# A change to a kernel

A Trainium2 kernel in raw Bass. Each change is traced through the code before it is run; then its result is given, and at the end why.

## The inputs

From the reference program:

~~~python
D_MODEL = 1024
BATCH = 1
SEQ = 512
DEPTH = 1
CHUNK = 64
LEFT_CHUNKS = 8
BAND = (LEFT_CHUNKS + 1) * CHUNK
Q_BLOCK = 128
MLA_HEADS = 8
MLA_Q_RANK = 256
MLA_KV_RANK = 128
MLA_NOPE = 64
MLA_ROPE = 32
MLA_QK = MLA_NOPE + MLA_ROPE
MLA_V = 64
ROPE_THETA = 10000.0
CA_HEADS = 8
CA_HEAD_DIM = 64
REL_CLIP = 128
D_MIX = MLA_HEADS * MLA_V + CA_HEADS * CA_HEAD_DIM
D_IN = MLA_Q_RANK + MLA_KV_RANK + MLA_ROPE + 3 * CA_HEADS * CA_HEAD_DIM
D_FF = 2816
CONV_WIDTH = 3
N_MOD = 6
EPS = 1e-6
NEG_INF = -1e30
PLE_DIM = 256
HEAD_DIM = 64
D_MIX_2 = D_MODEL
SB_HEADS = D_MIX_2 // 2 // HEAD_DIM
RET_HEADS = D_MIX_2 // 2 // HEAD_DIM
SB_WIDTH = SB_HEADS * HEAD_DIM
RET_WIDTH = RET_HEADS * HEAD_DIM
D_IN_2 = 3 * SB_WIDTH + 4 * RET_WIDTH
RET_CHUNK = 128
ROPE_BASE = 10000.0
N_EXPERTS = 32
TOP_K = 4
D_EXPERT = D_MODEL
SWIGLU_LIMIT = 7.0
SWIGLU_ALPHA = 1.702
MOE_BLOCK = 128
_drawn_inputs = setup_inputs
def setup_inputs(seed=0):
    out = dict(first_inputs(seed))
    for name, value in second_inputs(seed + 1).items():
        if name != "x":
            out[name + "_2"] = value
    return out
def setup_inputs(seed=0):
    import zlib
    import numpy as np
    out = dict(_drawn_inputs(seed))
    spreads = {}
    factors = {'g_q_latent': 5.261,
     'g_mla_q': 4.086,
     'g_mla_k': 5.913,
     'g_ca_q': 3.649,
     'g_ca_k': 4.397,
     'sb_q_gain_2': 4.136,
     'sb_k_gain_2': 4.453,
     'ret_q_gain_2': 3.098,
     'ret_k_gain_2': 3.193,
     'ret_gn_gain_2': 3.277,
     'ret_gn_bias_2': 8.282,
     'b_up_gate_2': 7.199,
     'b_down_2': 8.0,
     'g_ple_norm_2': 200.0,
     'b_router_2': 3.619}
    for name, (base, spread) in spreads.items():
        noise = np.random.default_rng([zlib.crc32(name.encode()), seed]).standard_normal(out[name].shape)
        drawn = base * np.exp(spread * noise) if base else spread * noise
        out[name] = __import__('jax').numpy.asarray(drawn.astype(out[name].dtype))
    for name, factor in factors.items():
        out[name] = (out[name] * factor).astype(out[name].dtype)
    return out
~~~

## The kernel

This version passes the check below. Parts that the changes do not touch are left out, as marked.

~~~python
import numpy as np
import concourse.bass as bass
from concourse import mybir
FP = mybir.dt.float32
BF = mybir.dt.bfloat16
FR = mybir.dt.float32r
I32 = mybir.dt.int32
U32 = mybir.dt.uint32
ALU = mybir.AluOpType
ACT = mybir.ActivationFunctionType
AX = mybir.AxisListType.X
P = 128
S = 512
NT = S // P
D = 1024
KT = D // P
# ... lines 17 to 26 left out
NE = 32
MAXSLOT = 50
TRASH = S
CW = 512
# ... lines 31 to 33 left out
HALVES = 2 * CHUNKS_E
SPLIT = list(range(HALVES))
# ... lines 36 to 41 stand in the diff
NV = VMK + 1
CWA = 2 * 2 * FB
VEC1, VEC2 = P, 256
VBA = VEC2 + 2 * FB
def constants():
    p = np.arange(P, dtype=np.float64)
    half1, half2 = ROPE // 2, HD // 2
    inv1 = 10000.0 ** (-np.arange(half1) / half1)
# ... lines 50 to 55 left out
    for par in range(2):
        for pair in range(H // 2):
            qdec[par * HD:(par + 1) * HD, pair] = np.exp(log_g[2 * pair + par] * (p + 1.0))[None]
            gch[par * HD:(par + 1) * HD, pair] = np.exp(log_g[2 * pair + par] * P)
    kdec = np.exp(log_g[None, :] * (P - 1 - p)[:, None])
    parts = [
        ("a", [("ident", np.eye(P)), ("inv1", np.tile(inv1, (P, 1))), ("inv2", np.tile(inv2, (P, 1)))]),
        ("b", [("strict", (p[None, :] < p[:, None]) * 1.0), ("negm", np.where(p[None, :] < p[:, None], 0.0, NEG)),
               ("dmat", dmat.reshape(P, -1)), ("qdec", qdec.reshape(P, -1)), ("kdec", kdec), ("gch", gch)]),
        ("c", [("tri", (p[:, None] <= p[None, :]) * 1.0), ("iota", np.tile(np.arange(S), (P, 1))),
# ... lines 66 to 72 stand in the diff
    for pack, entries in parts:
        start = at
# ... lines 75 to 79 left out
    return where, packs, np.concatenate(cols, axis=1).astype(np.float32)
def program(nc, g, out):
    where, packs, _ = constants()
    BASE = 16512
    KB = 1024
    names = [0]
    def at(off, shape, dt=FP, name=None):
        names[0] += 1
        return nc.alloc_sbuf_tensor_at(f"{name or 't'}_{names[0]}", shape, dt, offset=BASE + int(off))
# ... lines 89 to 95 left out
    C = [104 * KB]
    def take_C(shape, dt=FP, name=None):
        t = at(C[0], shape, dt, name)
        C[0] += -(-int(np.prod(shape[1:])) * 4 // 32) * 32
# ... lines 100 to 102 left out
    mod = take_C([P, 48], name="mod")
    stat = take_C([P, 96], name="stat")
# ... lines 105 to 110 stand in the diff
    den = take_C([P, 8], name="den")
    cvec = take_C([P, 8], name="cvec")
    eps = take_C([P, 1], name="eps")
    one = take_C([P, 1], name="one")
    qs = take_C([P, 1], name="qs")
    assert C[0] <= 112 * KB, C[0]
    R = 112 * KB
# ... lines 118 to 205 left out
    junk3 = at(R + 32 * KB, [P, D], name="junk3")
# ... lines 207 to 215 stand in the diff
    stage_at = [16 * KB, 24 * KB, 48 * KB, 56 * KB, 0, 8 * KB, 32 * KB, 40 * KB, 64 * KB, 72 * KB, 80 * KB, 88 * KB]
    stage = [at(o, [P, HALF], name=f"stage{i}") for i, o in enumerate(stage_at)]
    w_lo = [at(o, [P, HALF], FR, name=f"w_lo{i}") for i, o in enumerate(stage_at)]
# ... lines 219 to 225 left out
    el = [at(R + (72 + 2 * i) * KB, [P, CW], name=f"el{i}") for i in range(2)]
# ... lines 227 to 233 stand in the diff
    def cc(n):
        return conc[:, where[n][0]:where[n][0] + where[n][1]]
    T = [96 * KB]
    def take_T(shape, dt=FP, name=None):
        t = at(T[0], shape, dt, name)
        T[0] += -(-int(np.prod(shape[1:])) * (2 if dt == BF else 4) // 32) * 32
        return t
    logits = take_T([P, NT, NE], name="logits")
# ... lines 242 to 252 left out
    slot_f = take_T([P, MAXSLOT], name="slot_f")
# ... lines 254 to 259 left out
    place_at = take_T([P, NT * 4], name="place_at")
    slot_of = take_T([P, NT * 4], name="slot_of")
    row_of = take_T([P, NT * 4], name="row_of")
    empty = take_T([P, MAXSLOT], name="empty")
    idx_tab = take_T([P, MAXSLOT], name="idx_tab")
    picked = take_T([P, 3], name="picked")
    gates = take_T([P, MAXSLOT], name="gates")
    idx_f = take_T([P, 4], name="idx_f")
# ... lines 268 to 276 stand in the diff
    assert T[0] <= 104 * KB, T[0]
    bank = [nc.alloc_psum_tensor(f"bank{i}", [P, 512], FP) for i in range(8)]
# ... lines 279 to 286 left out
    def cols(w, c0, n, k0=0, kn=None):
        kn = kn or w.shape[0] // P
# ... lines 289 to 318 left out
        for j, (k0, kn) in enumerate(DK):
# ... lines 320 to 327 left out
    ND = len(chunks)
# ... lines 329 to 339 left out
    before = [max((j for j in range(i) if place[j] == place[i]), default=None) for i in range(ND)]
# ... lines 341 to 493 left out
    FU, TK = list(told), list(uses)
# ... lines 495 to 508 left out
    sem = nc.alloc_semaphore
# ... lines 510 to 520 left out
    bank_taken = [sem(f"bank_taken{i}") for i in range(8)]
# ... lines 522 to 525 left out
        "constants_set", "bias_windows", "conv_taps", "stick_q_gain", "top_values", "gate_exp"))
    s_con, s_vrow, s_c, s_pos, s_rows1, s_ext, s_biasr = (sem(n) for n in (
# ... lines 528 to 536 stand in the diff
    s_ms, s_rt, s_nrm = sem("head_mean_square"), sem("head_rms"), sem("head_normed")
    s_max, s_P, s_pv = sem("row_max"), sem("probs"), sem("pv_done")
    s_msk = sem("stick_masked")
    s_o = sem("attention_out")
    s_conv, s_cg, s_act, s_xr = sem("conv_done"), sem("gate_silu"), sem("mlp_act"), sem("x_updated")
# ... lines 542 to 554 stand in the diff
    s_bdn = sem("down_bias_in")
    s_back = [sem(f"sum_back{t}") for t in range(NT)]
    s_last, s_lhot = sem("last_rows"), sem("last_hot")
    s_out = sem("final_rows")
    s_held = sem("held")
# ... lines 560 to 570 left out
    UP_BANKS = ((0, 1), (2, 3))
# ... lines 572 to 574 left out
    UP_SHAPE = (len(UP_BANKS), 2 * D // len(UP_BANKS))
# ... lines 576 to 587 left out
    def taken(eng, label):
        b, n, m = bank_of[label]
        eng.wait_ge((late_taken if label in late else bank_taken)[b], n)
    def take(ins, label):
        ins.then_inc((late_taken if label in late else bank_taken)[bank_of[label][0]], 1)
# ... lines 593 to 601 left out
        return bass.AP(tensor=ap1d.tensor, offset=ap1d.offset, ap=[[0, parts], [1, n]])
# ... lines 603 to 628 left out
    def top_before(i, h):
        n = SPLIT.index(h)
        if isinstance(i, int):
            left = [(j, k) for j in range(i + 1) for k in SPLIT if (k < 8 or j) and (j, k) < (i, h) and top_of(k) == top_of(h)]
            return left[-1] if left else None
        return (i, SPLIT[n - TOPS]) if n >= TOPS else (i - 1, SPLIT[max(m for m in range(len(SPLIT)) if m % TOPS == n)])
    def slot_at(i):
        return slice(i, i + 1) if isinstance(i, int) else bass.ds(i, 1)
    def n_slots(eng):
        return eng.value_load(nb_i[0:1, 0:1], min_val=NE, max_val=47)
    with nc.Block() as block:
        @block.sync
        def _(sp):
# ... lines 642 to 646 left out
            def vectors():
# ... lines 648 to 650 left out
                for name, r0 in (("g_ca_q", VCQ), ("g_ca_k", VCK), ("sb_q_gain_2", VSQ), ("sb_k_gain_2", VSK)):
                    for half in range(2):
                        sp.dma_start(vrow[0][r0:r0 + 1, half * HD:(half + 1) * HD], v[name]).then_inc(s_vrow, 16)
# ... lines 654 to 687 left out
            for n, c in enumerate((2, 5)):
                src = v["b_ada"][0, c * D:(c + 1) * D]
                sp.dma_start(gbias[:, n, :], row_bcast(src, D)).then_inc(s_gb, 16)
# ... lines 691 to 695 left out
            sp.dma_start(conb[:, :], v["consts"][:, packs["b"][0]:packs["b"][0] + packs["b"][1]]).then_inc(s_conb, 16)
# ... lines 697 to 699 left out
            sp.dma_start(ptok[:, :, :], v["p_2"][0, 0].rearrange("(t p) n -> p t n", p=P)).then_inc(s_ptok, 16)
            load(number[("ple",)])
            full(sp, ("S", 2, 4 * H - 1))
            sp.dma_start(gnrow[:, 0, :], row_bcast(v["ret_gn_gain_2"][0, :], CW)).then_inc(s_gn, 16)
            sp.dma_start(gnrow[:, 1, :], row_bcast(v["ret_gn_bias_2"][0, :], CW)).then_inc(s_gn, 16)
# ... lines 705 to 708 left out
            full(sp, ("oT", 3, NT - 1))
            sp.dma_start(grow_f[:, :], row_bcast(v["g_ffn_norm_2"][0, :], D)).then_inc(s_grf, 16)
# ... lines 711 to 717 stand in the diff
                    src = v["w_down_2"][0, bass.ds(e, 1), k0:k0 + 2 * P, :].rearrange("e (k p) n -> p (e k) n", p=P)
                else:
                    n, k = divmod(h, UP_HALVES)
                    kn, wide = UP_SHAPE
                    src = v["w_up_gate_2"][0, bass.ds(e, 1), k * kn * P:(k + 1) * kn * P, n * wide:(n + 1) * wide]
                    src = src.rearrange("e (k p) n -> p (e k) n", p=P)
                sp.dma_start(stage[h][:, :].rearrange("p (k n) -> p k n", k=src.shape[1]), src).then_inc(stage_in[h], 16)
            for h in range(8):
                if h == 0:
                    full(sp, ("ple", NT - 1, 1))
                elif h == 2:
                    full(sp, ("wout2", 0, NT - 1))
                elif h == 4:
                    full(sp, ("wout2", 1, NT - 1))
                expert(h, 0, False)
            sp.wait_ge(s_acc, 16 * NT)
# ... lines 734 to 739 stand in the diff
                e, d = slot_reg(sp, i), slot_reg(sp, i - 1)
                for h in range(HALVES):
                    if h == 8:
# ... lines 743 to 748 stand in the diff
                expert(h, d, True)
            for j in range(4):
                h = GATES_AT + j
                half_done(sp, nb - 1, h)
                src = cols(w["w_ple_gate_2"], j // 2 * CW, CW, j % 2 * (KT // 2), KT // 2)
                sp.dma_start(stage[h][:, :].rearrange("p (k n) -> p k n", k=KT // 2), src).then_inc(stage_in[h], 16)
            half_done(sp, nb - 1, 11)
# ... lines 756 to 762 left out
        def _(pool):
# ... lines 764 to 810 left out
            def gather():
                pool.indirect_dma_start(out=rows[:, :], out_offset=None, in_=hn_d[:, :],
                                        in_offset=bass.IndirectOffsetOnAxis(ap=idx_in[:, 0:1], axis=0),
                                        bounds_check=S - 1, oob_is_err=False).then_inc(s_got, 16)
            def scatter():
                pool.indirect_dma_start(out=acc_d[:, :], out_offset=bass.IndirectOffsetOnAxis(ap=idx_out[:, 0:1], axis=0),
# ... lines 817 to 819 left out
                pool.wait_ge(bank_full[7], k + FU[7])
# ... lines 821 to 826 stand in the diff
                pool.nop().then_inc(s_held, 1)
            for t in range(NT):
                full(pool, ("wout2", 1, t))
            nc.gpsimd.memset(rows[:, :], 0.0).then_inc(s_rows0, 1)
            pool.wait_ge(s_rows0, 1)
            pool.wait_ge(s_idx, 1)
            gather()
            pool.wait_ge(s_tab, 1)
            pool.wait_ge(s_got, 16)
# ... lines 836 to 838 left out
            pool.wait_ge(s_got, 32)
            index(idx_in, 2, 2)
            rows_turned(2)
# ... lines 842 to 853 stand in the diff
                scatter()
            pool.wait_ge(s_got, nb * 16 + 32)
            pool.wait_ge(s_scat, nb * 16)
            pool.wait_ge(bank_full[4], nb + (FU[4] - 1))
            pool.nop().then_inc(s_held, 1)
# ... lines 859 to 861 left out
        def _(act_e):
# ... lines 863 to 898 left out
            def hT_hi(nz, t):
                taken(act_e, ("xT", nz, t, 1))
                taken(act_e, ("xT", nz, t, 0))
                dst = (hT_top[0], hTs[0])[nz]
                fn(dst[:, :, t * P:(t + 1) * P], hT[:, :, t * P:(t + 1) * P], ACT.Copy).then_inc(s_thi, 1)
            def top(label, *hs_):
                for h in hs_:
# ... lines 906 to 908 left out
                    src, _, dst, kn, n = half_cols(label, h)
# ... lines 910 to 962 left out
            def out_T(kind, t):
                label = ("oT", kind, t)
                cols_t = slice(t * P, (t + 1) * P)
                b = full(act_e, label)
                if kind == 0:
                    take(fn(hT[:, 4:8, cols_t], blk3(b[:, :]), ACT.Copy), label)
                else:
# ... lines 970 to 975 stand in the diff
            copy_out(modrow[0][:, :], ("ada", 0))
            b = full(act_e, ("vecs",))
            fn(vec[:, 8:NV], b[:, 8:NV], ACT.Copy)
            fn(vec[:, VEC1:VEC1 + CWA], b[:, VEC1:VEC1 + CWA], ACT.Copy)
            take(fn(vec[:, VEC2:VEC2 + 2 * FB + 48], b[:, VEC2:VEC2 + 2 * FB + 48], ACT.Copy), ("vecs",))
# ... lines 981 to 984 left out
            for j, (a, dst) in enumerate(zip(ang, (trig1, trig2))):
                act_e.wait_ge(s_ang, j + 1)
                fn(dst[:, :, :, :], a[:, :, :, :], ACT.Sin).then_inc(s_trig, 1)
# ... lines 988 to 1043 left out
            def while_attending(s):
                if 8 <= s < 12:
                    cols_t = slice((s - 8) * P, (s - 7) * P)
                    fn(hT_top[1][:, 4:8, cols_t], hT[:, 4:8, cols_t], ACT.Copy).then_inc(s_ohi, 1)
# ... lines 1048 to 1053 left out
            def up_hi(c, gv):
# ... lines 1055 to 1061 left out
                fn(u_hi[gv][:, :, :], up_half(c, gv), ACT.Copy).then_inc(s_uhi, 1)
            up_hi(0, 0)
            up_hi(0, 1)
            def act_hi(k):
# ... lines 1066 to 1068 left out
                fn(act_top[k][:, :], act[:, k, :], ACT.Copy).then_inc(s_ahi, 1)
# ... lines 1070 to 1098 left out
            def raw_hi(t):
                for j in range(2):
                    b = full(act_e, ("xT", 2, t, j))
                    fn(hT_top[2][:, 4 * j:4 * j + 4, t * P:(t + 1) * P], blk3(b[:, :]), ACT.Copy).then_inc(s_rawhi, 1)
# ... lines 1103 to 1168 left out
            def tiles_T(dst, k):
                for j, b in enumerate((6, 7)):
                    act_e.wait_ge(bank_full[b], k + FU[b])
                    fn(dst[0][:, 4 * j:4 * j + 4, :], blk3(bank[b][:, :]), ACT.Copy).then_inc(s_xhi, 1)
            def split_hi(i, *hs_):
                for h in hs_:
                    src = half_in(act_e, i, h)
                    last = top_before(i, h)
# ... lines 1177 to 1182 stand in the diff
            def glu_line(i, j):
                act_e.wait_ge(bank_full[2 + j], FU[2 + j] + 1 + i)
                fn(el[j][:, :], bank[2 + j][:, :], ACT.Identity, bias=one[:, 0:1]).then_inc(bank_taken[2 + j], 1)
# ... lines 1186 to 1188 left out
            def output(i, n, scattered=None):
# ... lines 1190 to 1193 left out
                act_e.nop().then_inc(s_held, 1)
                fn(ey[:, n * CW:(n + 1) * CW], bank[4 + n][:, :], ACT.Copy,
                   scale=gates[:, bass.ds(i, 1)]).then_inc(bank_taken[4 + n], 1)
# ... lines 1197 to 1201 left out
            def columns3(t):
                label = ("xT", 3, t, 0)
                b = full(act_e, label)
                take(fn(hT[:, 0:4, t * P:(t + 1) * P], blk3(b[:, :]), ACT.Copy), label)
            def scaled3(t):
# ... lines 1207 to 1209 left out
                    act_e.wait_ge(s_zd, 16)
                    act_e.wait_ge(s_scat, 16)
# ... lines 1212 to 1218 stand in the diff
            columns3(0)
            square3(2)
# ... lines 1221 to 1231 left out
            split_hi(0, 4)
            tiles_T(xeT, 1)
            split_hi(0, 5)
            take(fn(gatesT[:, :], full(act_e, ("gT",))[0:NE, :], ACT.Copy), ("gT",))
            act_e.wait_ge(s_slots, 1)
            glu_gate(0, 0)
            glu_gate(0, 1)
# ... lines 1239 to 1256 stand in the diff
            fn(stat[:, 95:96], eps[:, 0:1], ACT.Sqrt)
            def last_rows(n):
                if n == 0:
                    act_e.wait_ge(s_tab, 1)
                act_e.wait_ge(bank_full[4 + n], nb + FU[4 + n])
                act_e.nop().then_inc(s_held, 1)
                fn(ea[:, n * CW:(n + 1) * CW], bank[4 + n][:, :], ACT.Copy, scale=gates[:, bass.ds(nb - 1, 1)]).then_inc(s_last, 1)
            def gate_top(j):
# ... lines 1265 to 1269 left out
                fn(gate_hi[j][:, :], src[:, :], ACT.Copy).then_inc(s_top, 1)
# ... lines 1271 to 1275 left out
            def columns(t):
# ... lines 1277 to 1283 left out
                fn(hT_top[3][:, 0:4, cols_t], hT[:, 0:4, cols_t], ACT.Copy).then_inc(s_thi, 1)
                taken(act_e, ("xT", 4, t, 1))
                fn(hT_top[3][:, 4:8, cols_t], hT[:, 4:8, cols_t], ACT.Copy).then_inc(s_thi, 1)
# ... lines 1287 to 1312 left out
        def _(pe):
            mm = nc.tensor.matmul
            def acquire(label):
                b, n, m = bank_of[label]
                if n > 1:
                    pe.wait_ge((late_taken if label in late else bank_taken)[b], n - 1)
# ... lines 1319 to 1344 left out
            def project(chunk_label, label, hi, lo, nz=None, then=None, within=None):
                for h in range(2):
                    pe.wait_ge(s_low, half_no[chunk_label, h] + 1)
                    _, wl, wh, kn, n = half_cols(chunk_label, h)
# ... lines 1349 to 1420 left out
            pe.nop().then_inc(s_done, len(COUNTED))
# ... lines 1422 to 1483 left out
            def half(a, h, c0, n):
# ... lines 1485 to 1512 left out
            for c in range(FB // 2):
                for gv in range(2):
                    pe.wait_ge(s_ulo, 2 * c + gv + 1)
                    for b2 in range(2):
                        b = acquire(("up", c, b2, gv))
                        for k in range(KT):
                            wh, wl = (a[gv][:, k, b2 * P:(b2 + 1) * P] for a in (u_hi, u_lo))
# ... lines 1520 to 1534 left out
            for n in range(2):
                for j, (k0, kn) in enumerate(DK):
                    for h in range(2):
                        pe.wait_ge(s_low, half_no[("down", n, j), h] + 1)
                        _, wl, wh, kh, _ = half_cols(("down", n, j), h)
# ... lines 1540 to 1580 left out
            def ret_out(n):
# ... lines 1582 to 1586 left out
                for pair in range(H // 2):
                    if n:
                        mm(b[:, pair * P:(pair + 1) * P], rqdT[:, pair, n * P:(n + 1) * P], state[n - 1][:, pair, :], start=True, stop=False,
                           skip_group_check=True)
                    for h in (2 * pair, 2 * pair + 1):
                        ins = mm(b[:, h * HD:(h + 1) * HD], rS[n % 2][:, h, :], rv[:, n, h * HD:(h + 1) * HD], start=n == 0, stop=True,
                                 skip_group_check=True)
                publish(ins, ("rO", n))
            pe.wait_ge(s_ptok, 16)
# ... lines 1596 to 1652 left out
            pe.wait_ge(s_route, 1)
# ... lines 1654 to 1657 left out
            def gates_T():
                pe.wait_ge(s_route, 2)
# ... lines 1660 to 1663 left out
            def turn(src, k):
                for j, b in enumerate((6, 7)):
                    pe.wait_ge(bank_taken[b], k + TK[b])
# ... lines 1667 to 1669 left out
            def fill(lhs, banks, i, h, k0, first, last):
                hi, lo = lhs
                n = CW * len(banks)
                wh, wl = (a[:, :].rearrange("p (k n) -> p k n", n=n) for a in (w_hi[top_of(h)], w_lo[h]))
                kn = KT // 2 * CW // n
                at_ = {b: CW * j for j, b in enumerate(sorted(banks))}
                pe.wait_ge(s_hi, split_no(i, h))
                if last:
                    pe.wait_ge(s_lo, split_no(i, h))
# ... lines 1679 to 1698 stand in the diff
                    n, k = divmod(h, UP_HALVES)
                    banks = UP_BANKS[n]
# ... lines 1701 to 1711 stand in the diff
                    pe.wait_ge(bank_taken[b], k + TK[b])
                for b in (4, 5):
                    pe.wait_ge(bank_taken[b], TK[b] + i)
                for j in range(4):
                    fill(eaT, (4, 5), at_, h0 + j, 2 * j, j == 0, j == 3)
            def turn_ea(i, k):
                for j in range(2):
                    pe.wait_ge(bank_taken[j], TK[j] + 1 + i)
                turn(ea, k)
            def slot_table():
# ... lines 1722 to 1727 left out
            pe.wait_ge(s_pick, 1)
# ... lines 1729 to 1732 left out
            pe.wait_ge(s_got, 16)
# ... lines 1734 to 1738 left out
            pe.wait_ge(s_got, 32)
            turn(rows, 1)
            pe.wait_ge(s_done, len(COUNTED) + len([h for h in COUNTED if h < 8]))
            pe.nop().then_inc(s_done, len([h for h in COUNTED if h >= 8]))
            pe.wait_ge(s_slots, 1)
            nb = n_slots(pe)
            with pe.Fori(1, nb) as i:
# ... lines 1746 to 1748 left out
                pe.wait_ge(s_got, 16 * i + 32)
                turn(rows, 2 * i + 1)
                down(i - 1, i, 8, 2 * i + 1)
            def down_bias(t, n):
                b = acquire(("add", t, n))
                mm(b[:, :], gatesT[:, t * P:(t + 1) * P], bdn[:, n * CW:(n + 1) * CW], start=True, stop=False)
            def add_last(t):
                for n in range(2):
# ... lines 1757 to 1762 stand in the diff
                down_bias(t, 0)
            pe.wait_ge(bank_taken[3], nb + TK[3])
            down_bias(1, 1)
            turn_ea(nb - 1, 2 * nb)
            down_bias(0, 1)
            down(nb - 1, nb, 0, 2 * nb + 1)
# ... lines 1769 to 1785 left out
            def gate(t):
                for n in range(2):
                    b = acquire(("gate", t, n))
                    for k in range(KT):
# ... lines 1790 to 1793 left out
                        wh, wl = (a[:, k % 4 * CW:(k % 4 + 1) * CW] for a in (gate_hi[j], w_lo[GATES_AT + j]))
# ... lines 1795 to 1805 left out
        def _(dve):
            link = Chain(dve, chain_v)
            ve = nc.vector
            dve.nop().then_inc(s_lo, BEHIND)
            tt, ts, stt = ve.tensor_tensor, ve.tensor_scalar, ve.scalar_tensor_tensor
            def norm(nz, columns=None, then=None):
# ... lines 1812 to 1819 left out
                for t in range(NT):
# ... lines 1821 to 1825 left out
                    ts(rows_of(nz)[t % 2][:, :], x[:, t, :], stat[:, 40 + k:41 + k], None, ALU.mult).then_inc(s_xn, 1)
# ... lines 1827 to 1837 left out
            def hT_lo(nz, t):
                cols_t = slice(t * P, (t + 1) * P)
                hi, lo = ((hT_top[0], hT_low), (hTs[0], hTs[1]))[nz]
                dve.wait_ge(s_thi, nz * NT + t + 1)
                tt(lo[:, :, cols_t], hT[:, :, cols_t], hi[:, :, cols_t].bitcast(FP), ALU.subtract).then_inc(s_tlo, 1)
            def low(label, *hs_):
                for h in hs_:
                    dve.wait_ge(s_top, half_no[label, h] + 1)
                    src, dst, hi, kn, n = half_cols(label, h)
# ... lines 1847 to 1853 left out
            def out_low(kind, t):
                cols_t = slice(t * P, (t + 1) * P)
                dve.wait_ge(s_ohi, 4 * kind + t + 1)
                if kind == 0:
                    tt(hT_low[:, 4:8, cols_t], hT[:, 4:8, cols_t], hT_top[1][:, 4:8, cols_t].bitcast(FP), ALU.subtract).then_inc(s_olo, 1)
                    return
                label = ("oT", kind, t)
                k0 = {1: 0, 2: 0, 3: 4}[kind]
                hi = hT_top[1][:, 0:4, cols_t] if kind == 1 else out_top[kind - 2][:, :, cols_t]
# ... lines 1863 to 1896 left out
            def attention(kind, PR, PT, o, also=None):
                for s in range(4 * H + OT_LAG[kind] + 1):
                    if s < 4 * H:
# ... lines 1900 to 1902 left out
                        if kind == 0:
# ... lines 1904 to 1907 left out
                            lo = max(t - 1, 0) * P
# ... lines 1909 to 1913 left out
                        elif kind == 1:
# ... lines 1915 to 1917 left out
                            ts(c, c, hs[:, 3 * 32 + s:3 * 32 + s + 1], None, ALU.mult).then_inc(s_max, 1)
# ... lines 1919 to 2163 left out
            def act_lo(k):
                dve.wait_ge(s_ahi, k + 1)
                tt(act_low[:, k, :], act[:, k, :], act_top[k][:, :].bitcast(FP), ALU.subtract).then_inc(s_alo, 1)
            for i in range(FB + 1):
# ... lines 2168 to 2171 left out
                if i < FB:
# ... lines 2173 to 2186 left out
                    dve.nop().then_inc(s_taps, 1)
# ... lines 2188 to 2200 left out
            def raw_lo(t):
# ... lines 2202 to 2209 left out
                dve.nop().then_inc(s_tlo, 1)
# ... lines 2211 to 2217 left out
            dve.nop().then_inc(s_xn, NT)
# ... lines 2219 to 2222 left out
            dve.wait_ge(s_conb, 16)
# ... lines 2224 to 2294 left out
            def ret_var(n):
# ... lines 2296 to 2298 left out
                ts(st, st, 1.0 / HD, EPS, ALU.mult, ALU.add).then_inc(s_ms, 1)
# ... lines 2300 to 2318 left out
            dve.wait_ge(s_gn, 32)
            dve.wait_ge(s_sg, 1)
            ret_gate(0)
            for n in range(NT):
# ... lines 2323 to 2332 left out
                if n:
# ... lines 2334 to 2352 stand in the diff
                b = full(dve, label)
# ... lines 2354 to 2357 left out
                if n:
                    dve.nop().then_inc(s_xr, 1)
# ... lines 2360 to 2362 left out
            def split_lo(i, *hs_):
                for h in hs_:
                    dve.wait_ge(s_hi, split_no(i, h))
                    tt(w_lo[h][:, :], stage[h][:, :], w_hi[top_of(h)][:, :].bitcast(FP), ALU.subtract).then_inc(s_lo, 1)
            dve.wait_ge(s_conc, 16)
            ve.tensor_copy(found3[:, :, 0], cc("tok_high"))
# ... lines 2369 to 2375 stand in the diff
            dve.wait_ge(s_grf, 16)
# ... lines 2377 to 2406 left out
            dve.nop().then_inc(s_lT, 1)
# ... lines 2408 to 2416 left out
            tt(gate4[:, :, :], top8[:, :, 0:4], top8[:, :, 0:1].broadcast_to([P, NT, 4]), ALU.subtract).then_inc(s_top8, 1)
# ... lines 2418 to 2422 left out
            ve.tensor_reduce(chosen[:, :, :], eq4[:, :, :, :].rearrange("p t k e -> p t e k"), AX, ALU.max).then_inc(s_route, 1)
            def rest_T(dst, n):
                for j, b in enumerate((6, 7)):
                    dve.wait_ge(s_xhi, n + j + 1)
                    k = slice(4 * j, 4 * j + 4)
                    tt(dst[1][:, k, :], blk3(bank[b][:, :]), dst[0][:, k, :].bitcast(FP), ALU.subtract).then_inc(bank_taken[b], 1)
# ... lines 2429 to 2431 left out
            tt(pick[:, :, :], bc(cc("iota")[:, 0:P], 1, [P, NT, P]), rank[:, :, 0:1].broadcast_to([P, NT, P]), ALU.is_equal).then_inc(s_pick, 1)
# ... lines 2433 to 2437 left out
            stt(idx_f[:, 0:1], picked[:, 2:3], cc("no_trash"), picked[:, 1:2], ALU.mult, ALU.add).then_inc(s_empty, 1)
            dve.wait_ge(s_empty, 1)
            ts(idx_f[:, 1:2], idx_f[:, 0:1], picked[:, 0:1], cc("trash"), ALU.add, ALU.add).then_inc(s_row, 1)
            dve.wait_ge(s_row, 1)
            ve.tensor_copy(idx_in[:, :], idx_f[:, 1:2]).then_inc(s_idx, 1)
# ... lines 2443 to 2469 left out
            ve.tensor_copy(nb_i[:, :], ends[:, NE - 1:NE]).then_inc(s_slots, 1)
# ... lines 2471 to 2477 left out
            ve.tensor_reduce(gate_of[:, :, :], gate_eq[:, :, :, :].rearrange("p t k e -> p t e k"), AX, ALU.add).then_inc(s_route, 1)
            tt(row_hot[:, :, :], bc(cc("iota")[:, 0:P], 1, [P, NT * 4, P]), bc(row_of[:, :], 2, [P, NT * 4, P]),
               ALU.is_equal).then_inc(s_tabin, 1)
            def read_table():
# ... lines 2482 to 2487 left out
                dve.nop().then_inc(s_tab, 1)
            def glu(i, j):
                e_ = ea[:, j * CW:(j + 1) * CW]
                dve.wait_ge(bank_taken[2 + j], TK[2 + j] + 1 + i)
                ts(el[j][:, :], el[j][:, :], -6.0, 8.0, ALU.max, ALU.min).then_inc(s_lin, 1)
                dve.wait_ge(s_lin, 4 * i + (2 * j + 1))
# ... lines 2494 to 2501 stand in the diff
            split_lo(0, 6, 7)
# ... lines 2503 to 2509 stand in the diff
                split_lo(i, 4, 5)
                rest_T(eaT, 4 * i)
                split_lo(i, 6, 7, 8, 9, 10, 11)
# ... lines 2513 to 2522 stand in the diff
                tt(w_lo[GATES_AT + j][:, :], stage[GATES_AT + j][:, :], gate_hi[j][:, :].bitcast(FP), ALU.subtract).then_inc(s_low, 1)
            def add(t):
# ... lines 2525 to 2531 left out
                dve.nop().then_inc(s_xr, 1)
            def scaled(t):
# ... lines 2534 to 2538 left out
                ts(xn_late[t % 2][:, :], x[:, t, :], stat[:, 40 + k:41 + k], None, ALU.mult).then_inc(s_xn, 1)
            def columns(t):
# ... lines 2541 to 2546 left out
                for j in range(2):
                    dve.wait_ge(s_thi, 2 * NT + 2 * t + j + 1)
                    ks = slice(4 * j, 4 * j + 4)
                    tt(hT_low[:, ks, cols_t], hT[:, ks, cols_t], hT_top[3][:, ks, cols_t].bitcast(FP), ALU.subtract).then_inc(s_tlo, 1)
            def finish(t, n):
# ... lines 2552 to 2554 left out
                cs = slice(n * CW, (n + 1) * CW)
# ... lines 2556 to 2599 left out
~~~

## The check

Each version is built for the chip and then run in the instruction-level simulator with its race detector on. The run must end, and the outputs must be finite and agree with the reference within bounds. A version can fail by a data race, a semaphore race, a deadlock, NaN or inf, wrong values, a read of memory that it has not written, or a refusal by the build. The simulator fills memory that was never written with NaN and refuses most reads of bytes that still belong to an earlier tile.

## Change 1, to the kernel above

~~~diff
--- before.py
+++ after.py
@@ -36,6 +36,7 @@
 TOPS = 6
 GATES_AT = 4
 BEHIND = len([h for h in SPLIT if h >= 8])
+PRE = 8
 S_MAX = 0.9999933123588562
 VC, VGA, VGM, VG2, VGF, VGP, VQL, VKL, VCQ, VCK, VSQ, VSK, VCB = 0, 8, 16, 24, 32, 40, 48, 50, 51, 52, 53, 54, 55
 VMQ, VMK = VCB + 2 * FB, VCB + 2 * FB + 1
@@ -66,7 +67,7 @@
                ("slots", np.tile(np.arange(MAXSLOT), (P, 1))), ("tok_low", p[:, None] + P * (np.arange(NT) % 2)[None, :]),
                ("tok_high", np.tile(2 * P * (np.arange(NT) // 2), (P, 1))),
                ("trash", TRASH + p[:, None]), ("no_trash", -(TRASH + p[:, None])), ("trash_next", TRASH + 1 + p[:, None]),
-               ("tok_next", p[:, None] + 1 + P * np.arange(NT)[None, :]), ("pmod", np.tile((p % 32)[:, None], (1, P)))]),
+               ("tok_next", p[:, None] + 1 + P * np.arange(NT)[None, :])]),
     ]
     where, cols, packs = {}, [], {}
     at = 0
@@ -105,6 +106,7 @@
     trig1 = take_C([P, NT, 2, ROPE // 2], name="trig1")
     trig2 = take_C([P, NT, 2, HD // 2], name="trig2")
     soft = take_C([P, 64], name="soft")
+    HS_AT = C[0]
     hs = take_C([P, 416], name="hs")
     krope = take_C([P, NT, ROPE], name="krope")
     qtrig = take_C([P, NT, 4, ROPE // 2], name="qtrig")
@@ -207,9 +209,6 @@
     xn3 = [at(R + o * KB, [P, D], name=f"xn3_{i}") for i, o in enumerate((70, 74, 60, 64))]
     grow_f = at(R + 56 * KB, [P, D], name="grow_f")
     pp = at(R + 32 * KB, [P, NT, D], name="pp")
-    bsum = at(R, [NE, 2 * D], name="bsum")
-    brem = at(R + 12 * KB, [NE, 2 * D], name="brem")
-    btmp = at(R + 66 * KB, [NE, D], name="btmp")
     tmpx = at(R + 54 * KB, [P, CW], name="tmpx")
     zero = at(R + 62 * KB, [P, D], name="zero")
     HALF = CHUNK // 2
@@ -227,7 +226,8 @@
     pick = at(R + 80 * KB, [P, NT, P], BF, name="pick")
     found3 = at(R + 81 * KB, [P, NT, 3], BF, name="found3")
     last_hot = at(R + 80 * KB, [P, S], name="last_hot")
-    bias3 = at(R + 82 * KB, [3 * NE, 2 * D], BF, name="bias3")
+    bias_raw = at(R + 82 * KB, [1, 2 * CW], name="bias_raw")
+    bias_all = [at(o, [P, CW], name=f"bias_all{i}") for i, o in enumerate((HS_AT, R + 80 * KB))]
     bdn = at(R + 68 * KB, [NE, D], name="bdn")
     gatesT = at(R + 86 * KB, [NE, S], name="gatesT")
     conc = at(R + 88 * KB, [P, packs["c"][1]], name="conc")
@@ -268,9 +268,9 @@
     idx_all = take_T([P, MAXSLOT], I32, name="idx_all")
     idx_in = take_T([P, 1], I32, name="idx_in")
     idx_out = take_T([P, 1], I32, name="idx_out")
-    hot = take_T([3 * NE, P], BF, name="hot")
     nb_i = take_T([P, 1], I32, name="nb_i")
     ones = take_T([P, P], BF, name="ones")
+    one_row = take_T([1, P], name="one_row")
     tri = take_T([P, P], BF, name="tri")
     cntp = take_T([P, NE], name="cntp")
     brt = take_T([P, NE], name="brt")
@@ -528,9 +528,9 @@
         "consts_in", "vectors_in", "c_in", "positions_in", "gain_rows_in", "bias_ext_in", "bias_windows_in"))
     s_x = [sem(f"x_in{t}") for t in range(NT)]
     s_part = sem("modulation_part")
-    s_gb, s_conb, s_gn, s_grf, s_wrt, s_ptok, s_conc, s_bsum = (sem(n) for n in (
+    s_gb, s_conb, s_gn, s_grf, s_wrt, s_ptok, s_conc, s_raw = (sem(n) for n in (
         "gate_bias_in", "consts_b_in", "group_norm_rows_in", "ffn_gain_row_in", "router_in", "p_in",
-        "consts_c_in", "expert_bias_in"))
+        "consts_c_in", "up_bias_in"))
     s_kz = sem("ca_keys_zeroed")
     s_ang, s_trig, s_srep = sem("angles"), sem("trig"), sem("silu_c_rep")
     s_mod, s_sq, s_xn = sem("modulation"), sem("x_rms"), sem("x_normed")
@@ -542,13 +542,15 @@
     s_rqd, s_kd, s_rsq, s_sg = sem("rqd"), sem("k_decayed"), sem("ret_squares"), sem("ret_gate")
     s_zero, s_zd, s_acc = sem("zeros"), sem("zeros_out"), sem("moe_sum_init")
     s_hn = sem("hn_rows_out")
-    s_route, s_slots, s_b3 = sem("choices_gates_parts"), sem("slot_table"), sem("expert_bias_split")
-    s_pick, s_idx, s_got, s_hotu = (sem(n) for n in (
-        "pick_built", "gather_index", "rows_gathered", "hot_up"))
+    s_route, s_slots = sem("choices_gates_parts"), sem("slot_table")
+    s_bc, s_pre = sem("bias_broadcast"), sem("bias_in_bank")
+    s_pick, s_idx, s_got = (sem(n) for n in (
+        "pick_built", "gather_index", "rows_gathered"))
     s_scat = sem("scattered")
     s_wg = sem("router_gained")
     s_rawhi, s_rms2 = sem("raw_columns_hi"), sem("mix_rows_rms")
     s_lT, s_rms3, s_xr3 = sem("logits_in_columns"), sem("rows_rms"), sem("rows_scaled")
+    s_one = sem("row_of_ones")
     s_next, s_rows0 = sem("pool_indices"), sem("rows_cleared")
     s_tabin, s_tab = sem("table_operands"), sem("table_ready")
     s_tri = sem("triangle_and_ones")
@@ -711,7 +713,9 @@
             sp.dma_start(wrt[:, :, :], w["w_router_2"].rearrange("(k p) n -> p k n", p=P)).then_inc(s_wrt, 16)
             sp.dma_start(brt[:, :], row_bcast(v["b_router_2"][0, :], NE)).then_inc(s_wrt, 16)
             sp.dma_start(conc[:, :], v["consts"][:, packs["c"][0]:packs["c"][0] + packs["c"][1]]).then_inc(s_conc, 16)
-            sp.dma_start(bsum[:, :], v["b_up_gate_2"][0]).then_inc(s_bsum, 16)
+            def up_bias(e, half):
+                sp.dma_start(bias_raw[:, :], v["b_up_gate_2"][0, e, half * D:(half + 1) * D]).then_inc(s_raw, 16)
+            up_bias(slice(0, 1), 0)
             def expert(h, e, down):
                 if down:
                     k0 = h % 4 * 2 * P
@@ -734,6 +738,8 @@
             full(sp, ("router",))
             sp.wait_ge(s_hn, 16 * NT)
             sp.dma_start(bdn[:, :], v["b_down_2"][0]).then_inc(s_bdn, 16)
+            sp.wait_ge(s_bc, 2)
+            up_bias(slice(0, 1), 1)
             sp.wait_ge(s_slots, 1)
             nb = n_slots(sp)
             with sp.Fori(1, nb) as i:
@@ -743,6 +749,13 @@
                         full(sp, ("table",))
                     half_done(sp, i - 1, h)
                     expert(h, e if h < 8 else d, h >= 8)
+                    if h == 3:
+                        sp.wait_ge(s_bc, 4 * i)
+                        up_bias(bass.ds(e, 1), 0)
+                sp.wait_ge(s_bc, 4 * i + 2)
+                up_bias(bass.ds(e, 1), 1)
+            sp.wait_ge(s_bc, 4 * nb)
+            up_bias(slice(NE - 1, NE), 0)
             d = slot_reg(sp, nb - 1)
             for h in range(4):
                 half_done(sp, nb - 1, h)
@@ -821,6 +834,11 @@
             def index(dst, s, n):
                 nc.gpsimd.tensor_copy(dst[:, :], idx_all[:, slot_at(s)]).then_inc(s_next, 1)
                 pool.wait_ge(s_next, n)
+            def bias_rows(i, b):
+                pool.wait_ge(s_raw, 32 * i + (16 if b < 2 else 32))
+                pool.wait_ge(s_pre, PRE + 4 * i + (b - 5))
+                pool.nop().then_inc(s_held, 1)
+                nc.gpsimd.partition_broadcast(bias_all[b % 2][:, :], bias_raw[:, b % 2 * CW:(b % 2 + 1) * CW]).then_inc(s_bc, 1)
             def output_stands(i):
                 pool.wait_ge(bank_taken[4], TK[4] + 1 + i)
                 pool.wait_ge(bank_taken[5], TK[5] + 1 + i)
@@ -842,12 +860,18 @@
             gather()
             pool.wait_ge(s_slots, 1)
             nb = n_slots(pool)
+            bias_rows(1, 0)
+            bias_rows(1, 1)
             with pool.Fori(1, nb) as i:
+                bias_rows(i, 2)
+                bias_rows(i, 3)
                 pool.wait_ge(s_got, 16 * i + 32)
                 index(idx_in, i + 2, 2 * i + 1)
                 rows_turned(2 * i + 2)
                 pool.nop().then_inc(s_held, 1)
                 gather()
+                bias_rows(i + 1, 0)
+                bias_rows(i + 1, 1)
                 pool.wait_ge(s_scat, 16 * i)
                 index(idx_out, i - 1, 2 * i + 2)
                 output_stands(i - 1)
@@ -970,6 +994,7 @@
                     dst = hT_top[1][:, 0:4, cols_t] if kind == 1 else out_top[kind - 2][:, :, cols_t]
                     fn(dst, blk3(b[:, :]), ACT.Copy).then_inc(s_ohi, 1)
             act_e.nop().then_inc(s_hi, BEHIND)
+            act_e.nop().then_inc(s_pre, PRE)
             act_e.wait_ge(s_mset, 2)
             b = full(act_e, ("cT",))
             take(fn(cvec[:, :], b[:, 0:8], ACT.Silu), ("cT",))
@@ -1177,6 +1202,11 @@
                     if last is not None:
                         half_done(act_e, *last)
                     fn(w_hi[top_of(h)][:, :], src[:, :], ACT.Copy).then_inc(s_hi, 1)
+            def bias_in(i, *banks):
+                for b in banks:
+                    act_e.wait_ge(bank_taken[b], TK[b] + i)
+                    act_e.wait_ge(s_bc, 4 * i + b + 1)
+                    fn(bank[b][:, :], bias_all[b % 2][:, :], ACT.Copy).then_inc(s_pre, 1)
             def glu_gate(i, j):
                 act_e.wait_ge(bank_full[j], FU[j] + 1 + i)
                 fn(ea[:, j * CW:(j + 1) * CW], bank[j][:, :], ACT.Sigmoid, scale=1.702)
@@ -1212,7 +1242,7 @@
                 fn(xn3[t][:, :], x[:, t, :], ACT.Copy, scale=stat[:, k:k + 1]).then_inc(s_xr3, 1)
             act_e.wait_ge(s_conc, 16)
             fn(tri[:, :], cc("tri"), ACT.Copy).then_inc(s_tri, 1)
-            act_e.wait_ge(s_b3, 1)
+            taken(act_e, ("oT", 3, NT - 1))
             split_hi(0, 0, 1, 2)
             square3(0)
             square3(1)
@@ -1239,18 +1269,23 @@
             split_hi(0, 6, 7)
             glu_parts(0)
             tiles_T(xeT, 2)
-            split_hi(1, 0, 1, 2, 3)
+            split_hi(1, 0, 1)
+            bias_in(1, 0, 1)
+            split_hi(1, 2, 3)
             nb = n_slots(act_e)
             with act_e.Fori(1, nb) as i:
                 split_hi(i, 4, 5)
                 tiles_T(eaT, 2 * i + 1)
+                bias_in(i, 2, 3)
                 split_hi(i, 6, 7, 8, 9)
                 glu_gate(i, 0)
                 glu_gate(i, 1)
                 split_hi(i, 10, 11)
                 glu_parts(i)
                 tiles_T(xeT, 2 * i + 2)
-                split_hi(i + 1, 0, 1, 2, 3)
+                split_hi(i + 1, 0, 1)
+                bias_in(i + 1, 0, 1)
+                split_hi(i + 1, 2, 3)
                 output(i - 1, 0, 16 * i)
                 output(i - 1, 1)
             tiles_T(eaT, 2 * nb + 1)
@@ -1679,20 +1714,20 @@
                     for b in banks:
                         for k in range(kn):
                             cs = slice(at_[b], at_[b] + CW)
-                            mm(bank[b][:, :], hi[:, k0 + k, :], wh[:, k, cs], start=False, stop=False)
-                            mm(bank[b][:, :], lo[:, k0 + k, :], wh[:, k, cs], start=False, stop=False)
-                            ins = mm(bank[b][:, :], hi[:, k0 + k, :], wl[:, k, cs], start=False, stop=k == kn - 1)
+                            mm(bank[b][:, :], hi[:, k0 + k, :], wh[:, k, cs], start=False, stop=False, skip_group_check=banks[0] < 4 and not isinstance(i, int))
+                            mm(bank[b][:, :], lo[:, k0 + k, :], wh[:, k, cs], start=False, stop=False, skip_group_check=banks[0] < 4 and not isinstance(i, int))
+                            ins = mm(bank[b][:, :], hi[:, k0 + k, :], wl[:, k, cs], start=False, stop=k == kn - 1, skip_group_check=banks[0] < 4 and not isinstance(i, int))
                         ins.then_inc(bank_full[b], 1)
                     return
                 for k in range(kn):
                     for b in banks:
-                        mm(bank[b][:, :], hi[:, k0 + k, :], wh[:, k, at_[b]:at_[b] + CW], start=first and k == 0, stop=False)
+                        mm(bank[b][:, :], hi[:, k0 + k, :], wh[:, k, at_[b]:at_[b] + CW], start=first and k == 0, stop=False, skip_group_check=banks[0] < 4 and not isinstance(i, int))
                     for b in banks:
-                        mm(bank[b][:, :], lo[:, k0 + k, :], wh[:, k, at_[b]:at_[b] + CW], start=False, stop=False)
+                        mm(bank[b][:, :], lo[:, k0 + k, :], wh[:, k, at_[b]:at_[b] + CW], start=False, stop=False, skip_group_check=banks[0] < 4 and not isinstance(i, int))
                 pe.wait_ge(s_lo, split_no(i, h))
                 for k in range(kn):
                     for b in banks:
-                        ins = mm(bank[b][:, :], hi[:, k0 + k, :], wl[:, k, at_[b]:at_[b] + CW], start=False, stop=False)
+                        ins = mm(bank[b][:, :], hi[:, k0 + k, :], wl[:, k, at_[b]:at_[b] + CW], start=False, stop=False, skip_group_check=banks[0] < 4 and not isinstance(i, int))
                 ins.then_inc(s_done, 1)
             def up(i, *hs_):
                 for h in hs_:
@@ -1701,11 +1736,18 @@
                     if h == 0:
                         for b in (6, 7):
                             pe.wait_ge(bank_taken[b], TK[b] + 1 if isinstance(i, int) else 2 * i + TK[b])
-                        pe.wait_ge(s_hotu, i + 1)
-                    if k == 0:
+                    if h == 0 and isinstance(i, int):
+                        pe.wait_ge(s_one, 1)
+                        for b in range(4):
+                            pe.wait_ge(bank_taken[b], TK[b])
+                            pe.wait_ge(s_raw, 16 * (b // 2 + 1))
+                            ins = mm(bank[b][:, :], one_row[:, :], bias_raw[:, b % 2 * CW:(b % 2 + 1) * CW], start=True, stop=False)
+                            if b % 2:
+                                ins.then_inc(s_bc, 2)
+                    elif k == 0:
                         for b in banks:
-                            pe.wait_ge(bank_taken[b], TK[b] + i)
-                            mm(bank[b][:, :], hot[:, :], bias3[:, b * CW:(b + 1) * CW], start=True, stop=False)
+                            if not isinstance(i, int):
+                                pe.wait_ge(s_pre, PRE + 4 * i + (b - 3))
                     fill(xeT, banks, i, h, k * len(UP_BANKS), False, k == UP_HALVES - 1)
             def down(i, at_, h0, k):
                 for b in (6, 7):
@@ -1757,6 +1799,7 @@
                     b = bank[bank_of[("add", t, n)][0]]
                     publish(mm(b[:, :], last_hot[:, t * P:(t + 1) * P], ea[:, n * CW:(n + 1) * CW], start=False, stop=True), ("add", t, n))
             pe.wait_ge(s_bdn, 16)
+            pe.wait_ge(s_pre, 4 * nb + (PRE - 2))
             taken(pe, ("gT",))
             for t in range(2):
                 pe.wait_ge(bank_taken[2 * t], nb + TK[2 * t])
@@ -2334,19 +2377,6 @@
                     out_low(3, n - 1)
             out_low(3, NT - 1)
             ve.memset(zero[:, :], 0.0).then_inc(s_zero, 1)
-            dve.wait_ge(s_bsum, 16)
-            for c in range(2):
-                part_ = slice(c * D, (c + 1) * D)
-                for k in range(3):
-                    b3 = bias3[k * NE:(k + 1) * NE, part_]
-                    if k:
-                        left, before = (bsum, btmp) if k == 1 else (brem, bsum)
-                        back3 = before[:, :] if k == 1 else before[:, part_]
-                        link(ve.tensor_tensor(brem[:, part_], left[:, part_], back3, ALU.subtract))
-                    link(ve.tensor_copy(b3, (brem if k else bsum)[:, part_]))
-                    if k < 2:
-                        link(ve.tensor_copy(bsum[:, part_] if k else btmp[:, :], b3))
-            dve.nop().then_inc(s_b3, 1)
             low(("wout2", 1), 0)
             def residual2(n, t):
                 label = ("wout2", n, t)
@@ -2369,7 +2399,7 @@
             ve.tensor_copy(found3[:, :, 1], cc("tok_low"))
             ve.memset(found3[:, :, 2], 1.0)
             ve.memset(ones[:, :], 1.0)
-            ts(hot[:, :], cc("pmod")[0:3 * NE, :], 0.0, None, ALU.is_equal).then_inc(s_hotu, 1)
+            ve.memset(one_row[:, :], 1.0).then_inc(s_one, 1)
             dve.wait_ge(s_wrt, 32)
             tt(wrt[:, :, :], wrt[:, :, :], bc(vec[:, VGF:VGF + KT], 2, [P, KT, NE]), ALU.mult).then_inc(s_wg, 1)
             split_lo(0, 0, 1, 2)
@@ -2494,8 +2524,6 @@
                 stt(el[j][:, :], e_, S_MAX, el[j][:, :], ALU.min, ALU.mult).then_inc(s_lin, 1)
                 dve.wait_ge(s_lin, 4 * i + (2 * j + 2))
                 stt(e_, bank[j][:, :], 7.0, el[j][:, :], ALU.min, ALU.mult).then_inc(bank_taken[j], 1)
-            def hot_row(dst, s_, s):
-                ts(dst[:, :], cc("pmod")[0:3 * NE, :], slot_f[0:3 * NE, slot_at(s_)], None, ALU.is_equal).then_inc(s, 1)
             dve.wait_ge(s_slots, 1)
             split_lo(0, 4, 5)
             read_table()
@@ -2503,7 +2531,6 @@
             glu(0, 0)
             glu(0, 1)
             rest_T(xeT, 2)
-            hot_row(hot, 1, s_hotu)
             split_lo(1, 0, 1, 2, 3)
             nb = n_slots(dve)
             with dve.Fori(1, nb) as i:
@@ -2513,10 +2540,10 @@
                 glu(i, 0)
                 glu(i, 1)
                 rest_T(xeT, 4 * i + 2)
-                hot_row(hot, i + 1, s_hotu)
                 split_lo(i + 1, 0, 1, 2, 3)
             rest_T(eaT, 4 * nb)
             link(ve.tensor_copy(idx_f[:, 2:3], idx_all[:, bass.ds(nb - 1, 1)]))
+            dve.wait_ge(s_pre, 4 * nb + (PRE - 2))
             ts(last_hot[:, :], cc("iota"), idx_f[:, 2:3], None, ALU.is_equal).then_inc(s_lhot, 1)
             def gate_low(j):
                 dve.wait_ge(s_top, len(half_no) + j + 1)
~~~

### Trace

1. Hunks in order.
- `PRE = 8`: an offset for `s_pre`.
- "pmod" leaves constant pack c, so `conc` shrinks by 512 B per partition.
- `HS_AT` marks where `hs` begins.
- `bsum`, `brem`, `btmp`, `bias3` and `hot` go; `bias_raw` [1,1024], two `bias_all` [128,512] and `one_row` [1,128] come.
- `s_bsum`, `s_b3` and `s_hotu` go; `s_raw`, `s_bc`, `s_pre` and `s_one` come.
- SP gains `up_bias` DMAs.
- Pool gains `bias_rows`.
- ACT gains `bias_in` into banks 0-3, and its `s_b3` wait becomes `taken(("oT",3,NT-1))`.
- PE seeds banks 0-3 by matmul for slot 0 only; later slots use `start=False` on ACT-written data, with `skip_group_check`.
- The tail gains `s_pre` waits on PE and DVE.
- DVE loses the bias split and `hot_row`.

2. Space and overlap. `bias_all[0]` is 2048 B at `HS_AT`. `hs` is 416*4 = 1664 B and `krope` 4*32*4 = 512 B, together 2176 B, so `qtrig` is untouched. `bias_all[1]` covers R+80..82 KB, over `pick` (1 KB), `found3` and `last_hot`. `bias_raw` covers R+82..86 KB, exactly the 4 KB of the old `bias3`. `gatesT` starts at R+86. `one_row` takes 512 B from T where `hot` took 256; the T total cannot be formed from printed lines.

3. Who still uses those bytes? Pool first writes `bias_all` in `bias_rows(1,0)`, after its waits on `s_tab`, on `s_slots` and on `s_raw` >= 48. `s_tab` is the table read out by DVE, so PE's reads of `pick` and `found3` are over. `hs` and `krope` are attention scratch in the printed lines; any use during the expert phase would be in left-out lines. `last_hot` is written after `dve.wait_ge(s_pre, 4 * nb + (PRE - 2))`, checked in step 6.

4. `bias_raw` is now written by DMA after `full(sp, ("oT", 3, NT - 1))`, earlier than DVE wrote `bias3`. Could `out_low(3, ...)` still be using those bytes? The old DVE code wrote `bias3` before `low(("wout2", 1), 0)`, while `wout2` still needed the out columns, so they cannot have lain there. The transposes that read the rows are complete at that wait. Nothing printed conflicts.

5. Slot 0. PE: `s_one` >= 1, `bank_taken[b]` >= TK[b], `s_raw` >= 16 for b = 0, 1, then `s_bc` = 2; SP passes `s_bc` >= 2 and loads half 1; PE takes b = 2, 3 at `s_raw` >= 32, and `s_bc` = 4. SP's second load stands behind `s_acc`, router and `s_hn`; Pool waits for `s_acc` and `s_hn` before the gather that feeds slot 0's `xeT`, and the gather's index comes from the router's choices, so those come before anyway. Waiting for banks 2 and 3 at h = 0 instead of h = 4 could block if a counted use of them were published later by PE; the bank table is left out. The matmul has K = 1, fp32 operands, 512 columns and a full-partition output: legal, as `gatesT` by `bdn` is fp32 too.

6. Counts in the loop.
- i = 1: SP at h = 3 waits `s_bc` >= 4 and loads, `s_raw` = 48. `bias_rows(1,0)` needs 48 and `s_pre` >= 8+4-5 = 7; the ACT nop gave 8. `s_bc` = 5, and `bias_in(1,0)` waits 4+0+1 = 5. `bias_rows(1,1)` needs `s_pre` 8 and gives `s_bc` 6. After `bias_in(1,0,1)` `s_pre` = 10; PE waits 8+4-3 = 9, then 10.
- SP's end wait 4i+2 = 6 passes, `s_raw` = 64; `bias_rows(1,2)` wants 64 and `s_pre` 9, meaning `bias_in(1,0)` has freed `bias_all[0]`; (1,3) wants 10.
- Middle i: `bias_rows(i+1,0)` needs 4i+7, the count after `bias_in(i,2)`. It matches.
- Last: Pool trip nb-1 needs `s_raw` 32nb+16, from SP's post-loop `up_bias(slice(NE-1, NE), 0)` behind `s_bc` >= 4nb, which `bias_rows(nb-1,3)` meets. `s_pre` ends at 8+4(nb-1)+2 = 4nb+6, the tail's value.

7. Semaphore sharing. `s_bc` has PE and Pool as incrementers, but Pool's first increment needs `s_raw` 48, issued only after SP saw `s_bc` 4, so no wait can be met by the wrong one. Each `up_bias` is issued after an `s_bc` value that follows full consumption of the previous `s_raw` count, so two DMAs never fill one `s_raw` step together. This is the care that the Trainium skill's DMA page asks for with a shared semaphore.

8. Cycle search. SP at h = 3 of trip i needs `bias_rows(i-1,3)`, at the head of Pool's trip i-1, which needs SP's end of trip i-1. SP's end of trip i needs `bias_rows(i,1)`, hence `bias_in(i-1,3)`, all in trip i-1. ACT's `bias_in(i+1,0,1)` stands before `output(i-1)`, while Pool's `bias_rows(i+1,...)` stands before `output_stands(i-1)`; neither needs that output. SP's h = 8..11 loads in trip i need `half_done(i-1)`, from PE trip i-1, or the pre-increment.

9. One ordering stays open: PE's `up(i, 4...)` waits `s_pre` 4i+7, given after ACT's `tiles_T(eaT, 2 * i + 1)`, which needs `turn_ea(i-1, 2i)`. If PE ran half 4 before `turn_ea`, it would hang. PE's lines 1746 to 1748 are left out. ACT and DVE place the `eaT` work between halves 4, 5 and 6, 7; six `w_hi` buffers let the split of 4 and 5 run ahead, which fits `turn_ea` standing before half 4, but does not prove it.

10. PSUM. ACT writes do not alter the has-written bits. Slot 0's `start=True` matmul covers all 512 columns and 128 partitions of each bank, setting every bit; the loop has no `start=True` into banks 0-3, since `turn` uses 6, 7 and `down` 4, 5. So `start=False` adds onto the ACT-written bias, as the Trainium skill's PSUM page says happens where the bit is set. ACT writes after `bank_taken[b]` >= TK+i, that is after slot i-1's last reader, and PE starts after `s_pre`: no bank conflict. After the loop the adds reopen with `start=True`, behind `s_pre` 4nb+6.

11. Removed waits. `s_b3` ordered ACT's `split_hi(0,0,1,2)` after `out_low(3, NT-1)`; `taken(("oT",3,NT-1))` does that, losing only the order after the `zero` memset and the removed split. No printed line still names `pmod`, `s_hotu` or `s_bsum`. `partition_broadcast` reads partition 0 written by DMA, guarded by `s_raw`; its output is SBUF, legal for Pool.

12. Weighing. Counts, reuse guards and accumulation bits agree through first, middle and last trips. The riskiest access is PE accumulating onto ACT-written banks, closed by `pe.wait_ge(s_pre, PRE + 4*i + (b-3))` and slot 0's `start=True`. Remaining doubt is a hang from the unseen PE order, then unseen uses of `hs`. A pass is forecast.

Verdict before the run: it passes the check (chance of passing: 75 in 100).

### Result

The version passed the check.

## Why change 1 passed

A near version failed with a data race:

~~~text
RaceCondition: Serialization hazard (Pool instruction with Q7 core 2 reading SBUF partitions 32-47 then Pool instruction with Q7 core 0 reading SBUF partitions 32-47): the earlier instruction completes at semaphore $228 >= 48 and engine Pool has only waited for $228 >= 32 when the current instruction issues; two Q7 cores both reading, or both writing, the same 16 SBUF partitions at the same time can corrupt data and hang the Pool engine (seen on trn2 hardware). Make the Pool engine wait for the earlier instruction's completion before it issues the current one.
Earlier instruction:
[cut]
~~~

From that version to this one (the hunks that bear on the fault; 6 others are left out):

~~~diff
--- before.py
+++ after.py
@@ -226,6 +227,6 @@
     found3 = at(R + 81 * KB, [P, NT, 3], BF, name="found3")
     last_hot = at(R + 80 * KB, [P, S], name="last_hot")
-    bias_raw = at(R + 82 * KB, [P, CW], name="bias_raw")
-    bias_all = [at(R + o * KB, [P, CW], name=f"bias_all{i}") for i, o in enumerate((84, 80))]
+    bias_raw = at(R + 82 * KB, [1, 2 * CW], name="bias_raw")
+    bias_all = [at(o, [P, CW], name=f"bias_all{i}") for i, o in enumerate((HS_AT, R + 80 * KB))]
     bdn = at(R + 68 * KB, [NE, D], name="bdn")
     gatesT = at(R + 86 * KB, [NE, S], name="gatesT")
@@ -832,13 +836,12 @@
                 pool.wait_ge(s_next, n)
             def bias_rows(i, b):
-                pool.wait_ge(s_raw, 16 * i + 16)
+                pool.wait_ge(s_raw, 32 * i + (16 if b < 2 else 32))
                 pool.wait_ge(s_pre, PRE + 4 * i + (b - 5))
                 pool.nop().then_inc(s_held, 1)
-                nc.gpsimd.partition_broadcast(bias_all[b % 2][:, :], bias_raw[b * NE:b * NE + 1, :]).then_inc(s_bc, 1)
+                nc.gpsimd.partition_broadcast(bias_all[b % 2][:, :], bias_raw[:, b % 2 * CW:(b % 2 + 1) * CW]).then_inc(s_bc, 1)
             def output_stands(i):
                 pool.wait_ge(bank_taken[4], TK[4] + 1 + i)
                 pool.wait_ge(bank_taken[5], TK[5] + 1 + i)
                 pool.nop().then_inc(s_held, 1)
-            pool.nop().then_inc(s_bc, 4)
             for t in range(NT):
                 full(pool, ("wout2", 1, t))
~~~

The easiest place to break was `bias_rows`, which puts a Pool compute instruction just after an indirect gather with no `s_got` wait between them. In the near version each bias row lay on its own partition, `b * NE`, so for `b` = 1 `partition_broadcast` read `bias_raw` from partition 32.

Q7 cores are counted from the operand's start partition, so core 0 of that broadcast read partitions 32-47. Core 2 of an earlier Pool instruction whose operand starts at 0 reads those same partitions. The message states the rule: two cores may not both read the same 16 partitions at once without a wait.

The earlier instruction is likely the third `gather()`, which reads `idx_in`. Gathers add 16 each to `s_got`, so the third completes at 48, while Pool had waited for `s_got` 32. Those are the message's 48 and 32, with `bias_rows(1, 1)` likely the later instruction.

Here `bias_raw` is `[1, 2 * CW]` and the source is `bias_raw[:, b % 2 * CW:(b % 2 + 1) * CW]`. Every broadcast starts at partition 0, so core k meets only core k's partitions, and no wait on the gather is needed. The halves then share one row; the `s_raw` wait of `32 * i + (16 if b < 2 else 32)`, together with SP's `s_bc` wait before each later load, keeps each read on its own load.

On a chip. No chip run of this version is shown, and a pass in the simulator leaves that open.

The trace in hindsight. Steps 6, 7 and 10 carry the forecast: the `s_raw`, `s_bc` and `s_pre` counts recount correctly, and `start=True` for slot 0 sets the bits that the later adds rely on. The risk that the near version met went unasked: step 11 closed the broadcast on its `s_raw` guard and its SBUF output, without comparing Q7 cores with the gather in flight. It does note that the source is partition 0, which is the fact that matters. The pass settles, for the simulator, step 9's possible hang, step 5's early wait on banks 2 and 3, and step 3's use of `hs`; all three rested on left-out lines, as did step 4's place of the out columns and step 11's `taken`.

To carry over. When a Pool compute instruction is added beside an indirect DMA or another Pool instruction still in flight, compare the start partitions of their operands: different starts can put different Q7 cores on the same 16 partitions, and if both read, or both write, them, Pool must wait for the earlier completion.
